# A change to a kernel

A Trainium2 kernel in raw Bass. Each change is traced through the code before it is run; then its result is given, and at the end why.

## The inputs

From the reference program:

~~~python
D_MODEL = 1024
BATCH = 1
SEQ = 1024
DEPTH = 1
GRID_W = 64
CTX_LEN = 256
D_RWKV = 512
D_CONV = 512
RWKV_HEAD = 64
RWKV_HEADS = D_RWKV // RWKV_HEAD
CONV_WIDTH = 3
LORA_W = 64
LORA_A = 64
LORA_G = 128
N_EXPERTS = 16
EC_CAPACITY = 2
D_EXPERT = 1024
NORM_EPS = 1e-6
GN_EPS = 64e-5
RWKV_COLS = 3 * D_RWKV + LORA_W + LORA_A + LORA_G
CONV_COLS = 3 * D_CONV
D_IN = RWKV_COLS + CONV_COLS
HEAD_DIM = 64
A_HEADS = D_MODEL // (2 * HEAD_DIM)
A_KV_HEADS = max(1, A_HEADS // 4)
A_WINDOW = 128
B_HEADS = D_MODEL // (2 * HEAD_DIM)
B_PATTERNS = ((128, 1), (512, 4), (2048, 16))
BLOCK = 128
ROPE_THETA = 10000.0
EPS = 1e-6
NEG = -1e30
A_WIDTH = A_HEADS * HEAD_DIM
A_KV_WIDTH = A_KV_HEADS * HEAD_DIM
B_WIDTH = B_HEADS * HEAD_DIM
MIX_WIDTH = A_WIDTH + B_WIDTH
IN_SPLITS = (A_WIDTH, A_KV_WIDTH, A_KV_WIDTH, A_WIDTH, B_WIDTH, B_WIDTH, B_WIDTH, B_WIDTH)
IN_WIDTH = sum(IN_SPLITS)
_drawn_inputs = setup_inputs
def setup_inputs(seed=0):
    out = dict(first_inputs(seed))
    for name, value in second_inputs(seed + 1).items():
        if name != "x":
            out[name + "_2"] = value
    return out
def setup_inputs(seed=0):
    import zlib
    import numpy as np
    out = dict(_drawn_inputs(seed))
    spreads = {}
    factors = {'c_ctx': 3.86,
     'norm1_g': 5.147,
     'norm2_g': 8.0,
     'w_lora_up': 22.987,
     'a0': 2.817,
     'k_k': 24.163,
     'k_a': 5.674,
     'gn_g': 64.0,
     'gn_b': 64.0,
     'final_g': 2.77,
     'norm_gain_2': 3.054,
     'q_norm_a_2': 8.0,
     'k_norm_a_2': 8.0,
     'sinks_a_2': 200.0,
     'q_norm_b_2': 8.0,
     'k_norm_b_2': 8.0}
    for name, (base, spread) in spreads.items():
        noise = np.random.default_rng([zlib.crc32(name.encode()), seed]).standard_normal(out[name].shape)
        drawn = base * np.exp(spread * noise) if base else spread * noise
        out[name] = __import__('jax').numpy.asarray(drawn.astype(out[name].dtype))
    for name, factor in factors.items():
        out[name] = (out[name] * factor).astype(out[name].dtype)
    return out
~~~

## The kernel

This version passes the check below. Parts that the changes do not touch are left out, as marked.

~~~python
from contextlib import ExitStack
import numpy as np
import concourse.bass as bass
from concourse import mybir
F32 = mybir.dt.float32
F32R = mybir.dt.float32r
U32 = mybir.dt.uint32
ALU = mybir.AluOpType
ACT = mybir.ActivationFunctionType
AX = mybir.AxisListType.X
P = 128
D = 1024
KT = D // P
T = 1024
TT = T // P
# ... lines 16 to 19 left out
C = 64
# ... lines 21 to 23 left out
HP = 4
NRW = 14
NE = 16
CAP = 128
SECOND = 32
# ... lines 29 to 34 left out
def _constants():
# ... lines 36 to 39 left out
    parts = {
        "ident": (p == j),
        "flip": (p + j == P - 1),
        "head": (p // C == j // C),
# ... lines 44 to 100 left out
def sb(nc, ctx, name, shape, dt=F32):
    return ctx.enter_context(nc.sbuf_tensor(name, shape, dt))
class Signals:
    def __init__(self, nc):
        self.nc, self.held = nc, []
    def new(self, name):
        self.held.append(self.nc.alloc_semaphore(name=name))
        return self.held[-1]
    def clear(self):
        self.nc.clear_and_free_semaphores(self.held)
        self.held = []
        self.nc.all_engine_barrier()
def sems(nc, signals, *names):
    return [signals.new(n) for n in names]
def ring_sems(nc, signals, name, n):
    return [signals.new(f"{name}{i}") for i in range(n)]
def phase_project(nc, g, ctx0):
    NB = 4
    NX = TA // P
    WR, SR, RR, MR = 2, 3, 4, 2
# ... lines 121 to 129 stand in the diff
    kept = [(n, j) for n, (kind, j) in enumerate(order) if kind == "rw" and j < 12]
    kept_no = {j: q for q, (n, j) in enumerate(kept)}
    HEADS = [n + 2 for n, (kind, j) in enumerate(order) if kind == "rw" and 4 <= j < 8]
    FIRST = order.index(("rw", 8))
    turns = {FIRST + 2 + j: j for j in range(HP)}
    BLOCKS_OF = (range(0, 4), range(4, 8), range(8, 10))
    with ExitStack() as ctx:
        with ExitStack() as early:
            ada = sb(nc, early, "ada_w_first", [P, NB, KT, 512])
            rest = sb(nc, early, "x_rest", [P, 4, D])
        hTh = sb(nc, ctx, "hT_hi", [P, KT, TA], F32R)
        hTl = sb(nc, ctx, "hT_lo", [P, KT, TA], F32R)
        sq = rest[:, 0, :]
        part = rest[:, 1, :].rearrange("p (r n) -> p r n", r=2)
        three = sb(nc, ctx, "x_rows", [P, 3, D])
        ss = sb(nc, ctx, "x_ss", [P, NX])
        rs = sb(nc, ctx, "x_rs", [P, NX])
        w = sb(nc, ctx, "w_in_ring", [P, WR, KT, P])
# ... lines 148 to 155 left out
        ksq, kn = work[:, RR + MR], work[:, RR + MR + 1]
# ... lines 157 to 160 left out
        xg_all = ksq
# ... lines 162 to 164 left out
        loaded, rows_t, cols, sig_ok, cond_ok = sems(nc, ctx0, "par_loaded", "par_turned", "par_cols", "par_sig", "par_cond")
        ada_in = ring_sems(nc, ctx0, "ada_in", NB)
        parts_ok, part_ok, summed, modded = sems(nc, ctx0, "ada_parts", "ada_part_taken", "ada_summed", "ada_done")
# ... lines 168 to 170 left out
        (sumsq, scaled, turned, put_v, put_a, ready, prod, copied, mixed, ksq_ok, khead, kk_ok, chain_v,
         khread, kcopied, rooted, kroot, h_hi, h_lo, w_hi, w_lo, vturned, vcopied) = sems(nc, ctx0, "pj_sumsq", "pj_scaled", "pj_turned", "pj_put_v", "pj_put_a", "pj_ready", "pj_prod",
# ... lines 173 to 185 left out
        def _(sp):
            def load_w(n):
                kind, j = order[n]
                if n >= WR:
                    sp.wait_ge(w_lo, n - WR + 1)
                at = column(kind, j)
                sp.dma_start(w[:, n % WR, :, :], win[:, :, at:at + P]).then_inc(w_l[n % WR], 16)
            sp.dma_start(g.const[:, :], g.i["consts"]).then_inc(loaded, 16)
            for name, k in ROWS:
                at = ROW_AT[name][0]
                sp.dma_start(prow[at:at + k, :], g.flat(name).rearrange("(r n) -> r n", n=P)).then_inc(loaded, 16)
            at = 0
            for name, k in ROWS2:
                sp.dma_start(prow2[at:at + k, :], g.flat(name).rearrange("(r n) -> r n", n=P)).then_inc(loaded, 16)
                at += k
            for i in range(NX):
                sp.dma_start(xin[i], ctx_v[i] if i < 2 else x_v[i - 2]).then_inc(x_in[i], 16)
            for b in range(NB):
                if b == NB - 1:
                    for n in range(WR):
                        load_w(n)
# ... lines 207 to 212 stand in the diff
            def store_values(j):
                pool.wait_ge(vcopied, 3 * j + 3)
                for a in range(2):
                    pool.dma_start(vt[j, :, :, a], turned_values(j).rearrange("p (i a c) -> p i a c", a=2, c=C)[:, :, a]).then_inc(vstored[j % 2], 16)
            for q, (n, j) in enumerate(kept):
                if n - 1 in turns:
                    store_values(turns[n - 1])
                pool.wait_ge(mixed, n + 1)
                pool.dma_start(scr[j // 4 + 1, j % 4], mix[:, q % MR, :].rearrange("p (c t) -> p c t", t=C)).then_inc(stored[q % MR], 16)
                if 4 <= j < 8:
                    pool.wait_ge(kk_ok, j - 3)
                    pool.dma_start(scr[0, j % 4], kn[:, :].rearrange("p (c t) -> p c t", t=C)).then_inc(stored[2], 16)
            for r in range(MR):
                pool.wait_ge(stored[r], 16 * (len(kept) // MR))
            pool.wait_ge(stored[2], 16 * 4)
            for r in range(2):
                pool.wait_ge(vstored[r], 32 * HP // 2)
        def split_w(act, n):
# ... lines 231 to 237 left out
        def _(act):
            at = sum(k for _, k in ROWS2)
            for n, name in enumerate(("w0", "a0", "k_a")):
# ... lines 241 to 271 left out
            for k in range(KT):
                for lo, hi, j in COLS:
                    last = act.activation(hTh[:, k, lo:hi], xT[:, k, lo:hi], ACT.Identity, scale=a1[:, k, j:j + 1], bias=g.mod[:, k, j:j + 1])
                if k % 2:
                    for lo, hi, j in COLS:
                        last = act.activation(xT[:, k, lo:hi], xT[:, k, lo:hi], ACT.Identity, scale=a1[:, k, j:j + 1], bias=g.mod[:, k, j:j + 1])
# ... lines 278 to 287 left out
            for n in range(NT):
                kind, j = order[n]
                if n - 1 in turns:
                    take_values(turns[n - 1], 2)
                act.wait_ge(prod, n + 1)
                if n >= RR:
                    act.wait_ge(mixed, n - RR + 1)
                a = 3 * (n % 2)
                if kind == "rw":
                    act.activation(raw[:, n % RR, 0:TC], g.ps[a][:, 0:TC], ACT.Copy)
                act.activation(raw[:, n % RR, TC:TC + 512], g.ps[a + 1][:, :], ACT.Copy)
                act.activation(raw[:, n % RR, TC + 512:TA], g.ps[a + 2][:, :], ACT.Copy).then_inc(copied, 1)
                if n + SR < NT:
                    split_w(act, n + SR)
                if n in HEADS:
                    for q, (lo, hi) in enumerate(THIRDS):
                        act.wait_ge(khread, 3 * HEADS.index(n) + q + 1)
                        act.activation(ksq[:, lo:hi], ksq[:, lo:hi], ACT.Sqrt).then_inc(kroot, 1)
# ... lines 306 to 311 stand in the diff
        @block.vector
        def _(dve):
            step = Chain(dve, chain_v)
            def split_lo(n):
                dve.wait_ge(w_hi, n + 1)
                if n == 0:
                    dve.wait_ge(turned, NX)
                dve.tensor_tensor(wl[:, n % SR, :, :], w[:, n % WR, :, :], wh[:, n % SR, :, :], ALU.subtract).then_inc(w_lo, 1)
            dve.memset(g.cond[:, :, :], 0.0).then_inc(cond_ok, 1)
            dve.wait_ge(rows_t, 2)
            dve.tensor_copy(g.pcol[:, :], g.ps[6][:, 0:NROWS]).then_inc(cols, 1)
            dve.tensor_copy(g.pcol2[:, :], g.ps[7][:, 0:48]).then_inc(cols, 1)
            dve.wait_ge(sig_ok, 1)
            dve.wait_ge(cond_ok, 1)
            dve.tensor_tensor(g.cond[:, :, 0:2].rearrange("p k j -> p j k"),
                              g.pcol2[:, 0:16].rearrange("p (j k) -> p j k", j=2),
                              sig[:, :].rearrange("p (j k) -> p j k", j=2), ALU.mult).then_inc(cond_ok, 1)
            dve.wait_ge(cols, 2)
# ... lines 330 to 359 left out
            for k in range(KT):
                dve.wait_ge(h_hi, k + 1)
                if k % 2 == 0:
                    for lo, hi, j in COLS:
                        last = dve.tensor_scalar(xT[:, k, lo:hi], xT[:, k, lo:hi], a1[:, k, j:j + 1], g.mod[:, k, j:j + 1], ALU.mult, ALU.add)
                    step(last)
                dve.tensor_tensor(hTl[:, k, :], xT[:, k, :], hTh[:, k, :], ALU.subtract).then_inc(h_lo, 1)
            for n in range(WR, SR):
                split_lo(n)
            def shift(n, j, dst):
                src = raw[:, n % RR, :]
                step(dve.tensor_scalar(dst, src, g.omu[:, j:j + 1], None, ALU.mult))
                s = src[:, TC:TA].rearrange("p (r c) -> p r c", c=GRID)
                d = dst[:, TC:TA].rearrange("p (r c) -> p r c", c=GRID)
                pairs = [(d[:, :, 1:], s[:, :, :-1]), (d[:, :, :-1], s[:, :, 1:]),
                         (d[:, 1:, :], s[:, :-1, :]), (d[:, :-1, :], s[:, 1:, :]),
                         (dst[:, 1:TC], src[:, 0:TC - 1]), (dst[:, 0:TC - 1], src[:, 1:TC])]
                for i, (o, f) in enumerate(pairs):
                    ins = dve.scalar_tensor_tensor(o, f, g.mus[:, j, i:i + 1], o, ALU.mult, ALU.add)
# ... lines 379 to 388 stand in the diff
                    step(dve.reciprocal(sl, sl))
                    last = dve.tensor_tensor(kn[:, lo:hi], kn[:, lo:hi], sl, ALU.mult)
# ... lines 391 to 396 stand in the diff
                    finish_key(HEADS.index(n))
                if kind == "rw":
                    dve.wait_ge(copied, n + 1)
                    slot = kept_no.get(j, 0) % MR
                    if j < 12 and kept_no[j] >= MR:
                        dve.wait_ge(stored[slot], 16 * (kept_no[j] // MR))
                        if 0 <= kept_no[j] - MR - kept_no[8] < HP:
                            dve.wait_ge(vturned, 3 * (kept_no[j] - MR - kept_no[8]) + 3)
                    dst = mix[:, slot, :] if j < 12 else g.lora[:, :] if j == 12 else xg_all[:, :]
                    shift(n, j, dst).then_inc(mixed, 1)
                    dve.wait_ge(mixed, n + 1)
                if kind == "rw" and 4 <= j < 8:
                    h = j - 4
                    if h >= 1:
                        dve.wait_ge(stored[2], 16 * h)
                    dve.tensor_scalar(kn[:, :], dst, g.p("k_k")[:, h:h + 1], None, ALU.mult).then_inc(ksq_ok, 1)
                    dve.wait_ge(ksq_ok, h + 1)
                elif kind == "rw" and j == 13:
                    dve.tensor_copy(g.xg[:, :], xg_all[:, TC:TA])
                elif kind == "u":
# ... lines 417 to 424 left out
                    dve.tensor_tensor(o, o, rb, ALU.mult).then_inc(mixed, 3)
        @block.tensor
        def _(pe):
# ... lines 428 to 454 left out
                for k in range(KT):
                    mm = pe.transpose(g.ps[2 * (i % 2) + k // 4][:, (k % 4) * P:(k % 4 + 1) * P],
                                      xin[i][:, k * P:(k + 1) * P], g.c("ident"))
                mm.then_inc(turned, 1)
            for b in range(NB + 1):
                if b < NB:
                    modulation(b)
                if b >= 1:
                    add_up(b - 1)
            pe.wait_ge(put_v, NX)
            pe.wait_ge(put_a, NX)
            def turn_values(j, i):
                q = 3 * j + i
                pe.wait_ge(mixed, FIRST + 1 + j)
                if q < 2:
                    pe.wait_ge(khread, 12)
                else:
                    pe.wait_ge(vcopied, q - 1)
# ... lines 473 to 478 stand in the diff
                if n >= 2:
                    pe.wait_ge(copied, n - 1)
                a = 3 * (n % 2)
                parts = ((wl, hTh), (wh, hTl), (wh, hTh))
# ... lines 483 to 488 stand in the diff
                        lhsT = lhs[:, n % SR, k, :]
                        at = dict(start=(k == 0 and p == 0), stop=(k == KT - 1 and p == 2))
                        if kind == "rw":
                            pe.matmul(g.ps[a][:, 0:TC], lhsT, rhs[:, k, 0:TC], **at)
# ... lines 493 to 506 stand in the diff
def phase_wkv(nc, g, ctx0):
    LV = range(1, len(LEVELS))
    LAST = LV[-1]
    NS = NCH
    NH = 2 * HP
    W = HP * C
    names = {
        "pe": ["g0", "g1", "g2", "g3"] + [f"{k}{l}" for l in LV for k in "ztd"] + ["r0", "u", "s"],
        "dve": ["g0", "g1", "g2", "g3"] + [f"w{l}" for l in LV] + ["s"],
        "act": ["e0", "e1", "e2", "e3"] + [f"{k}{l}" for l in LV[:-1] for k in "ty"] + ["a", f"t{LAST}", f"y{LAST}", "r0", "u"],
        "pool": ["key", "end", "b", "ai", "y0a", "y0"],
    }
    def at(engine, s, name):
        return s // 2 * len(names[engine]) + names[engine].index(name) + 1
    def th(s):
        return s // 2 + 1
    def chunk_of(s, d):
        return s if d == 0 else (NCC - 1 - s if s < NCC else NCH - 1 + NCC - s)
    def ny(s):
        return (s - NCC) // 2 + 1 if s >= NCC else 0
    def heads(ap):
        return ap.rearrange("p (h t) -> p h t", t=C)
    def inside(s):
# ... lines 530 to 536 stand in the diff
        group = []
        for q in range(2):
            v = Shared()
            v.chunk = sb(nc, ctx, f"chunk{q}", [P, 3, NH, C])
            v.feat = sb(nc, ctx, f"feat{q}", [P, 6, NH, C])
            v.sw, v.a, v.x, v.gx, v.pi, v.kd = (v.feat[:, i] for i in range(6))
            v.are = [sb(nc, ctx, f"are{q}{i}", [P, NH, 3, C]) for i in range(2)]
            v.end = [sb(nc, ctx, f"end{q}{i}", [P, NH]) for i in range(2)]
            v.bk = sb(nc, ctx, f"bkb{q}", [P, NH, 3, C])
            v.gram = [sb(nc, ctx, f"gram{q}{d}", [P, NH, 3, C]) for d in range(2)]
            v.uv = [sb(nc, ctx, f"uv{q}{d}", [P, NH, C]) for d in range(2)]
            v.sv = [sb(nc, ctx, f"sv{q}{d}", [P, NH, C]) for d in range(2)]
            v.ai, v.y, v.r0 = (sb(nc, ctx, f"{n}{q}", [P, NH, C]) for n in ("ai", "y", "r0"))
            v.t = sb(nc, ctx, f"t{q}", [P, HP, 2, C])
            v.w = sb(nc, ctx, f"w{q}", [P, 2, HP, C])
            v.B = [g.ps[4 * q + i] for i in range(4)]
            v.P, v.Q = v.B[0:2], v.B[2:4]
            group.append(v)
        chunk_in = ring_sems(nc, ctx0, "wk_chunk_in", 2)
        values_in = ring_sems(nc, ctx0, "wk_values_in", 2)
        pe_done = ring_sems(nc, ctx0, "wk_products", 2)
        dve_done = ring_sems(nc, ctx0, "wk_vector", 2)
        act_done = ring_sems(nc, ctx0, "wk_scalar", 2)
        pool_done = ring_sems(nc, ctx0, "wk_pool", 2)
        a_done = ring_sems(nc, ctx0, "wk_a_by_b", 2)
        a_taken = ring_sems(nc, ctx0, "wk_a_by_b_taken", 2)
        lora_done = ring_sems(nc, ctx0, "wk_logits", 2)
        logits_ok = ring_sems(nc, ctx0, "wk_logits_taken", 2)
        tanh_w = ring_sems(nc, ctx0, "wk_tanh_w", 2)
        tanh_a = ring_sems(nc, ctx0, "wk_tanh_a", 2)
        sums_ok = ring_sems(nc, ctx0, "wk_sums", 2)
        exp_done = ring_sems(nc, ctx0, "wk_exp", 2)
        ends_ok = ring_sems(nc, ctx0, "wk_ends", 2)
        ab_ok = ring_sems(nc, ctx0, "wk_features_ab", 2)
# ... lines 571 to 578 stand in the diff
            return ap.unsqueeze(2).to_broadcast([ap.shape[0], ap.shape[1], C])
        @block.sync
        def _(sp):
            def chunk(s):
                for d in range(2):
# ... lines 584 to 592 stand in the diff
                v = group[s % 2]
                if inside(s + 2):
                    sp.wait_ge(r_ok[s % 2], th(s))
                    chunk(s + 2)
                if s >= 2:
                    sp.wait_ge(pe_done[s % 2], at("pe", s - 2, "s"))
                    if ny(s - 2):
                        sp.wait_ge(y_done[s % 2], ny(s - 2))
                for d in range(2):
                    c = chunk_of(s, d)
                    for dst in (v.uv[d], v.sv[d]):
                        sp.dma_start(dst[HALVES[1 - d], :, :], heads(g.vt[c * C:(c + 1) * C, :])).then_inc(values_in[s % 2], 16)
        @block.gpsimd
        def _(pool):
            step = Chain(pool, chain_p)
            for d in range(2):
                ins = pool.memset(group[0].sv[d][HALVES[d], :, :], 0.0)
            ins.then_inc(zeroed, 1)
            pool.wait_ge(zeroed, 1)
            pool.wait_ge(halved, 1)
            eye = g.c("eye").unsqueeze(1)
            def fade(s):
# ... lines 615 to 620 left out
                ins.then_inc(fade_done, 1)
                pool.wait_ge(fade_done, s + 1)
# ... lines 623 to 627 left out
            def a_and_one(s):
                v = group[s % 2]
                pool.wait_ge(a_taken[s % 2], th(s))
                pool.tensor_tensor(v.ai[:, :, :], v.ai[:, :, :], eye.to_broadcast([P, NH, C]), ALU.add).then_inc(pool_done[s % 2], 1)
# ... lines 632 to 640 left out
            def end_block(s):
                v = group[s % 2]
                pool.wait_ge(ends_ok[s % 2], th(s))
                pool.tensor_tensor(v.are[s // 2 % 2][:, :, 2], eye.to_broadcast([P, NH, C]),
                                   over_tokens(v.end[s // 2 % 2][:, :]), ALU.mult).then_inc(pool_done[s % 2], 1)
                pool.wait_ge(pool_done[s % 2], at("pool", s, "end"))
            def first_inverse(s, name):
                v, lo = group[s % 2], 0 if name == "y0a" else HP
                pool.wait_ge(dve_done[s % 2], at("dve", s, "g1" if name == "y0a" else "g3"))
                for d in range(2):
                    ins = pool.tensor_tensor(v.y[HALVES[d], lo:lo + HP], v.gram[d][HALVES[d], lo:lo + HP, 0],
                                             eye[HALVES[d]].to_broadcast([C, HP, C]), ALU.add)
                ins.then_inc(pool_done[s % 2], 1)
                pool.wait_ge(pool_done[s % 2], at("pool", s, name))
            for h in TURNS:
                if inside(h - 1):
                    fade(h - 1)
                if inside(h + 1):
                    second_b(h + 1)
                    a_and_one(h + 1)
                if inside(h + 2):
                    key(h + 2)
                    end_block(h + 2)
                if inside(h + 1):
                    first_inverse(h + 1, "y0a")
# ... lines 666 to 672 stand in the diff
                act.wait_ge(pe_done[s % 2], at("pe", s, f"t{l}"))
                act.activation(v.t[:, :, :, :].rearrange("p j d t -> p (j d t)"), v.Q[0][:, :], ACT.Copy).then_inc(act_done[s % 2], 1)
            def inverse(s, l):
                v = group[s % 2]
                act.wait_ge(pe_done[s % 2], at("pe", s, f"d{l}"))
                for i in range(2):
                    ins = act.activation(v.y[:, i::2, :], heads(v.Q[i][:, 0:W]), ACT.Copy)
                ins.then_inc(act_done[s % 2], 1)
            def end_columns(s, p):
                v = group[s % 2]
                act.wait_ge(dve_done[s % 2], at("dve", s, f"g{p}"))
                banks = v.P if p % 2 else v.Q
                for d in range(2):
                    ins = act.activation(v.gram[d][:, 2 * p:2 * p + 2, 2],
                                         banks[d][:, 0:6 * C].rearrange("p (h a t) -> p h a t", h=2, a=3)[:, :, 2], ACT.Copy)
                ins.then_inc(act_done[s % 2], 1)
            def take_r0(s):
                v = group[s % 2]
# ... lines 691 to 704 left out
            def decay_rate(s):
                v = group[s % 2]
                act.wait_ge(logits_ok[s % 2], th(s))
                step(act.activation(v.sw, v.sw, ACT.Tanh, scale=0.5))
                act.activation(v.sw, v.sw, ACT.Identity, bias=g.c("one")).then_inc(tanh_w[s % 2], 1)
            def learning_rate(s):
                v = group[s % 2]
                act.activation(v.a, v.a, ACT.Tanh, scale=0.5).then_inc(tanh_a[s % 2], 1)
# ... lines 713 to 761 left out
        def _(dve):
# ... lines 763 to 766 left out
            def mark(ins):
                chain.n += 1
                ins.then_inc(chain_v, 1)
# ... lines 770 to 786 left out
            def a_by_b(s):
                v = group[s % 2]
                dve.wait_ge(a_done[s % 2], th(s))
                dve.tensor_tensor(v.ai[:, :, :], heads(v.B[3][:, :]), g.c("turn").unsqueeze(1).to_broadcast([P, NH, C]),
                                  ALU.mult).then_inc(a_taken[s % 2], 1)
            def new_state(s):
                v, n = group[s % 2], group[(s + 1) % 2]
                dve.wait_ge(pe_done[s % 2], at("pe", s, "s"))
                dve.wait_ge(fade_done, s + 1)
# ... lines 796 to 808 left out
            def logits(s):
                v = group[s % 2]
                dve.wait_ge(lora_done[s % 2], th(s))
                for kind, dst in enumerate((v.sw, v.a)):
                    ins = dve.tensor_tensor(dst, heads(v.Q[kind][:, :]), over_tokens(g.unit(kind)), ALU.add)
                ins.then_inc(logits_ok[s % 2], 1)
            def sums(s):
# ... lines 816 to 818 left out
                dve.wait_ge(chain_v, n)
                dve.tensor_tensor(v.x[0:C], v.pi[0:C], v.sw[0:C], ALU.subtract)
                n = mark(dve.tensor_tensor(v.x[C:P], over_tokens(v.pi[C:P, :, C - 1]), v.pi[C:P], ALU.subtract))
                dve.wait_ge(chain_v, n)
# ... lines 823 to 843 left out
            def feature_b(s):
                v = group[s % 2]
                dve.wait_ge(chain_v, sw_no[s])
                dve.scalar_tensor_tensor(v.bk[:, :, 0], v.chunk[:, 0], -0.5, v.sw, ALU.mult, ALU.mult).then_inc(ab_ok[s % 2], 1)
            mark(dve.tensor_scalar(ka[:, :], g.unit(2), 0.5, None, ALU.mult))
            dve.tensor_scalar(oka[:, :], g.unit(2), -0.5, 1.0, ALU.mult, ALU.add).then_inc(halved, 1)
            dve.wait_ge(zeroed, 1)
            dve.wait_ge(halved, 1)
# ... lines 852 to 891 left out
        def _(pe):
            def r0(s):
# ... lines 894 to 898 left out
                for n in range(NH):
# ... lines 900 to 902 left out
            def solve(s):
                v = group[s % 2]
                pe.wait_ge(act_done[s % 2], at("act", s, "r0"))
                for n in range(NH):
# ... lines 907 to 909 left out
            def carry(s):
                v = group[s % 2]
                pe.wait_ge(act_done[s % 2], at("act", s, "u"))
                for n in range(NH):
# ... lines 914 to 916 left out
            def outputs(s):
                v = group[s % 2]
                places = [(HP * half + j, HALVES[half], slice(j * C, (j + 1) * C)) for j in range(HP) for half in range(2)]
                for i, (n, rows, cols) in enumerate(places):
                    for d in range(2):
                        pe.matmul(v.B[d][rows, cols], v.sv[d][HALVES[d], n], v.are[s // 2 % 2][HALVES[d], n, 1], start=(i < 2), stop=False)
                for i, (n, rows, cols) in enumerate(places):
                    for d in range(2):
                        mm = pe.matmul(v.B[d][rows, cols], v.uv[d][:, n], v.gram[d][:, n, 1], start=False, stop=(i >= NH - 2))
                mm.then_inc(y_done[s % 2], 1)
            def products(s):
                v = group[s % 2]
                pe.wait_ge(ab_ok[s % 2], th(s))
                for n in range(NH):
# ... lines 931 to 954 left out
            def logits(s):
                v = group[s % 2]
                if s >= 2:
                    pe.wait_ge(dve_done[s % 2], at("dve", s - 2, "g2"))
                    pe.wait_ge(act_done[s % 2], at("act", s - 2, "e2"))
                for half in range(2):
                    for j in range(HP):
                        n, c0 = HP * half + j, (2 * j + half) * C
                        for d in range(2):
                            c = chunk_of(s, d) * C
                            for k in range(2):
                                mm = pe.matmul(v.Q[k][HALVES[d], n * C:(n + 1) * C], up[HALVES[k], d, c0:c0 + C], g.lora[HALVES[k], c:c + C],
# ... lines 967 to 978 left out
                            mm = pe.matmul(v.P[d][HALVES[par], j * C:(j + 1) * C], v.ai[HALVES[d], 2 * j + par], v.y[HALVES[d], 2 * j + par],
                                           start=True, stop=True)
                mm.then_inc(pe_done[s % 2], 1)
            def turned(s, l):
                v = group[s % 2]
                if l == 1 and inside(s + 2):
                    pe.wait_ge(logits_ok[s % 2], th(s + 2))
                for j in range(HP):
                    mm = pe.transpose(v.Q[0][:, j * P:(j + 1) * P], v.y[:, 2 * j:2 * j + 2].rearrange("p j t -> p (j t)"), g.c("ident"))
                mm.then_inc(pe_done[s % 2], 1)
            def join(s, l):
                v = group[s % 2]
                pe.wait_ge(act_done[s % 2], at("act", s, f"t{l}"))
                pe.wait_ge(dve_done[s % 2], at("dve", s, f"w{l}"))
                for j in range(HP):
                    for d in range(2):
                        for par in range(2):
# ... lines 996 to 1003 stand in the diff
                    z(h, 1)
                    turned(h, 1)
                if inside(h - 1):
                    r0(h - 1)
                if inside(h):
                    join(h, 1)
                if inside(h - 1):
                    solve(h - 1)
                if inside(h + 1):
                    products(h + 1)
                if inside(h):
                    z(h, 2)
                    turned(h, 2)
                if inside(h - 1):
                    carry(h - 1)
                if inside(h):
                    join(h, 2)
                if inside(h - 1) and h - 1 >= NCC:
# ... lines 1022 to 1047 left out
def phase_heads_out(nc, g, ctx0, blocks):
# ... lines 1049 to 1056 left out
    for q, kind in enumerate(kinds):
        seq[kind, seen.get(kind, 0)] = q
        seen[kind] = seen.get(kind, 0) + 1
    with ExitStack() as ctx:
        up = sb(nc, ctx, "lora_up2", [P, HP * P])
# ... lines 1062 to 1074 left out
        multiplied, taken_part, summed, taken, row_in = sems(
            nc, ctx0, "ada_multiplied", "ada_part_taken2", "ada_summed2", "ada_taken_second", "ada_row_in")
        adaw = g.i["ada_w"].rearrange("l (k p) n -> p (l k) n", p=P)
        loaded, chain_v = sems(nc, ctx0, "ho_loaded", "ho_chain")
# ... lines 1079 to 1081 left out
        lora_ok, xg_ok, picked, a_read, kk_ok, squared, inverted, raised, rks_ok, shifted = sems(
# ... lines 1083 to 1099 left out
        def _(sp):
# ... lines 1101 to 1109 left out
            for d in range(2):
                sp.dma_start(up[C * d:C * d + C, :], g.i["a_lora_up"][0, d]).then_inc(loaded, 16)
# ... lines 1112 to 1115 left out
            for dst, at in ((g.g1, 2 * D), (g.g2, 5 * D)):
# ... lines 1117 to 1125 left out
        def _(pe):
# ... lines 1127 to 1152 left out
            def rates(i):
# ... lines 1154 to 1156 left out
                for d in range(2):
                    half = slice(C * d, C * d + C)
                    pe.matmul(g.ps[bank(f"a{d}", i)][:, :], up[half, hp * P:(hp + 1) * P],
                              g.lora[half, TC + q * HALF:TC + (q + 1) * HALF], start=True, stop=True).then_inc(done["a"], 1)
# ... lines 1161 to 1164 left out
            def spread(i):
# ... lines 1166 to 1169 left out
                pe.matmul(into("bonus", i)[:, :], g.c("head"), tok(rks, i), start=True, stop=True).then_inc(done["bonus"], 1)
            for i in range(NP_):
                pe.matmul(into("mean", i)[:, :], g.c("head"), tok(g.yT, i), start=True, stop=True).then_inc(done["mean"], 1)
            pe.wait_ge(picked, HP + 3)
            into("var", 0)
            for i, (hp, q) in enumerate(pieces):
# ... lines 1176 to 1202 left out
        def _(act):
# ... lines 1204 to 1229 left out
            act.activation(g.lora[0:C, TC:TA], g.lora[C:P, TC:TA], ACT.Copy).then_inc(lora_ok, 1)
# ... lines 1231 to 1253 left out
        def _(dve):
            step = Chain(dve, chain_v)
# ... lines 1256 to 1266 left out
            def take(b):
                dve.wait_ge(summed, b + 1)
                if blocks[b] in ROWS_OF:
                    dst = (g.g1 if blocks[b] < 6 else g.g2)[:, ROWS_OF[blocks[b]] * 512:(ROWS_OF[blocks[b]] + 1) * 512]
# ... lines 1271 to 1287 left out
            for hp in range(HP):
                dve.tensor_copy(pick[:, hp, 2 * hp:2 * hp + 2], g.c("head")[:, 0:P:C]).then_inc(picked, 1)
# ... lines 1290 to 1320 left out
def phase_mix_out(nc, g, ctx0):
    with ExitStack() as ctx:
# ... lines 1323 to 1334 left out
        rw = sb(nc, ctx, "router", [P, KT, NE])
        aff = sb(nc, ctx, "aff", [P, TT, NE])
        mx = sb(nc, ctx, "aff_max", [P, TT])
        w_hi, w_lo, m_hi, m_lo, rw_in, chain_v, chain_a = sems(
# ... lines 1339 to 1342 left out
        prod, x1_ok, sumsq, xn_ok, turned, h2_ok, logit, ex_ok, shifted, aff_ok, aff_t = sems(
# ... lines 1344 to 1355 left out
        def _(sp):
            sp.dma_start(rw[:, :, :], g.i["router_w"].rearrange("l (k p) n -> p (l k) n", p=P)).then_inc(rw_in, 16)
# ... lines 1358 to 1379 left out
        def _(pe):
# ... lines 1381 to 1387 left out
            def route(t):
# ... lines 1389 to 1391 left out
                for k in range(KT):
                    mm = pe.matmul(g.ps[6][:, t * NE:(t + 6) * NE], h2[:, t % 2, k, :],
                                   rw[:, k, :].unsqueeze(1).to_broadcast([P, 6, NE]), start=(k == 0), stop=(k == KT - 1))
                mm.then_inc(logit, 1)
            for t in range(TT):
# ... lines 1397 to 1399 left out
                for k in range(KT):
                    if t == 0:
                        pe.wait_ge(w_lo, k + 1)
                    for p, (lhs, rhs) in enumerate(((ml, wh), (mh, wl), (mh, wh))):
# ... lines 1404 to 1415 left out
            for t in range(TT):
                lo, rows = (t, NE) if t < TT // 2 else (t - 2, SECOND + NE)
                mm = pe.transpose(g.ps[t // 4][0:rows, (t % 4) * P:(t % 4 + 1) * P],
                                  aff[:, lo:t + 1, :].rearrange("p t e -> p (t e)"), g.c("ident"))
            mm.then_inc(aff_t, 1)
        @block.scalar
        def _(act):
# ... lines 1423 to 1433 left out
            for t in range(TT):
                act.wait_ge(x1_ok, t + 1)
                act.activation(sq[:, :], x1[:, t % 2, :], ACT.Square, accum_out=ss[:, t:t + 1]).then_inc(chain_a, 1)
                act.wait_ge(chain_a, t + 1)
# ... lines 1438 to 1450 left out
        def _(dve):
            step = Chain(dve, chain_v)
# ... lines 1453 to 1487 left out
def phase_experts(nc, g, ctx0):
# ... lines 1489 to 1492 left out
    for e in range(NE):
        loads += [(kind, e, h) for kind in ("gate", "up") for h in range(PARTS)]
# ... lines 1495 to 1497 left out
    place = {x: n for n, x in enumerate(loads)}
    with ExitStack() as ctx:
# ... lines 1500 to 1519 left out
        (w_read, hi_ok, lo_ok, xs_t, xs_put, xs_hi, xs_ok, sig, gs, hid_ok, hid_t, hid_hi, hidT_ok, o_ok, added, top, top_t, later, flipped, picked, chain_v) = sems(
# ... lines 1521 to 1526 left out
        src = {"gate": g.i["exp_w_gate"], "up": g.i["exp_w_up"], "down": g.i["exp_w_down"]}
        tasks = {}
        for e in range(NE):
            tasks[after("gate", e)] = ("gate", e)
            tasks[after("up", e)] = ("up", e)
            tasks[after("down", e)] = ("down", e)
        @block.sync
        def _(sp):
            for n, (kind, e, h) in enumerate(loads):
# ... lines 1536 to 1560 left out
        def _(pe):
# ... lines 1562 to 1577 left out
            def product(kind, e, bank, lhs_hi, lhs_lo):
                for h in range(PARTS):
                    n = place[kind, e, h]
                    pe.wait_ge(lo_ok, n + 1)
                    for k in range(PART):
                        kk = h * PART + k
                        for p, (lhs, wide) in enumerate(((lhs_lo, wh[:, n % RH]), (lhs_hi, wl[:, n % RH]), (lhs_hi, wh[:, n % RH]))):
# ... lines 1585 to 1596 left out
            for e in range(NE + 1):
                if e < NE:
# ... lines 1599 to 1602 left out
                    product("up", e, 4, xsh, xsl)
# ... lines 1604 to 1614 left out
        def _(act):
# ... lines 1616 to 1633 left out
            for n in range(1, len(loads) + 1):
# ... lines 1635 to 1641 left out
                if kind == "up" and e + 1 < NE:
                    put_xs(e + 1)
                turned = 0 if (kind, e) == ("up", 0) else e + 1 if kind == "down" and e + 1 < NE else -1
# ... lines 1645 to 1652 left out
        def _(dve):
            step = Chain(dve, chain_v)
# ... lines 1655 to 1679 left out
            value, index = g.ps[6][:, 0:NE], g.ps[6][:, NE:2 * NE]
            dve.tensor_tensor(taken[:, :], halves[:, 0, 0], value, ALU.is_ge)
            step(dve.scalar_tensor_tensor(offset[:, :], halves[:, 0, 1], -float(T // 2), index, ALU.add, ALU.subtract))
            dve.tensor_tensor(g.valsT[:, :], halves[:, 0, 0], value, ALU.max)
            step(dve.tensor_tensor(offset[:, :], offset[:, :], taken[:, :], ALU.mult))
            step(dve.scalar_tensor_tensor(offset[:, :], index, float(T // 2), offset[:, :], ALU.add, ALU.add))
# ... lines 1686 to 1688 left out
            for n in range(1, len(loads) + 1):
# ... lines 1690 to 1697 left out
                if kind == "up":
# ... lines 1699 to 1706 left out
                if kind == "down":
# ... lines 1708 to 1710 left out
                    for q in range(2):
                        s = slice(q * 512, (q + 1) * 512)
                        last = dve.scalar_tensor_tensor(o[:, e % 2, s], g.ps[6 + q][:, :], g.valsT[:, e:e + 1], g.g2[:, s], ALU.mult, ALU.mult)
                    last.then_inc(o_ok, 1)
                turned = 0 if (kind, e) == ("up", 0) else e + 1 if kind == "down" and e + 1 < NE else -1
# ... lines 1716 to 1722 left out
def phase_second_project(nc, g, ctx0):
# ... lines 1724 to 1730 left out
    with ExitStack() as ctx:
# ... lines 1732 to 1757 left out
        rows_in, h_out, rooted, ok, rooted2, scaled, turned, h_hi, h_lo, chain_a = sems(
# ... lines 1759 to 1761 left out
        w_hi, w_lo, released = sems(nc, ctx0, "sp_w_hi", "sp_w_lo", "sp_w_read")
        (tab_in, gain_in, prod, squared, hroot, hsum, taken, rot, rturned, rput, chain_v, sig_ok) = sems(
# ... lines 1764 to 1772 left out
        rot_no = {x: i for i, x in enumerate(rots)}
        gates = [(n, t) for n, t in tiles if BLOCKS[n][2] in ("ga", "gb")]
        gate_no = {x: i for i, x in enumerate(gates)}
# ... lines 1776 to 1786 left out
        def _(sp):
            sp.dma_start(x[0], x_v[0]).then_inc(x_in[0], 16)
            for q, (blk, k) in enumerate(pieces):
# ... lines 1790 to 1795 left out
                if q == WR - 1:
                    sp.dma_start(rope[:, :, :, :], g.i["rope"].rearrange("p (t q c) -> p t q c", t=TT, q=4)).then_inc(tab_in, 16)
                    for i, name in enumerate(("q_norm_a_2", "k_norm_a_2", "q_norm_b_2", "k_norm_b_2")):
                        sp.dma_start(gains[:, i, :], g.i[name].to_broadcast([P, HD])).then_inc(gain_in, 16)
        @block.gpsimd
        def _(pool):
# ... lines 1802 to 1817 left out
            for q, (blk, k) in enumerate(pieces):
# ... lines 1819 to 1837 left out
        def _(pe):
# ... lines 1839 to 1856 left out
            for m, (n, t) in enumerate(tiles):
# ... lines 1858 to 1866 left out
                for k in range(KT):
# ... lines 1868 to 1870 left out
                    for p, (lhs, rhs) in enumerate(((hTl, wh), (hTh, wl), (hTh, wh))):
# ... lines 1872 to 1885 left out
        def _(act):
# ... lines 1887 to 1890 left out
            def store_gate(i):
                n, t = gates[i]
                act.wait_ge(taken, tiles.index((n, t)) + 1)
# ... lines 1894 to 1896 left out
            def root(t, j):
# ... lines 1898 to 1900 left out
                act.activation(xn[t % 2], x[t % HT], ACT.Square, accum_out=ss[:, j, t:t + 1]).then_inc(chain_a, 1)
                root.n += 1
                act.wait_ge(chain_a, root.n)
# ... lines 1904 to 1931 left out
            for m, (n, t) in enumerate(tiles):
# ... lines 1933 to 1966 left out
        def _(dve):
            step = Chain(dve, chain_v)
# ... lines 1969 to 1976 left out
            def low(t):
                dve.wait_ge(h_hi, t + 1)
                for i in range(2):
                    hi, lo = (h[:, 4 * i:4 * i + 4, :] for h in parts_of(t))
                    last = dve.tensor_tensor(lo, g.ps[6 + i][:, :].rearrange("p (k t) -> p k t", t=P), hi, ALU.subtract)
# ... lines 1982 to 1994 left out
            for m, (n, t) in enumerate(tiles):
# ... lines 1996 to 2048 left out
def phase_second_attend(nc, g, ctx0):
    pairs = [(0, hp, t) for hp in range(AH // 2) for t in range(TT)] + [(1, hp, t) for t in range(TT) for hp in range(BH // 2)]
    NPAIR = len(pairs)
    with ExitStack() as ctx:
# ... lines 2053 to 2061 left out
        (loaded, sunk, qk, part, maxed, exped, pturned, pcopied_v, pcopied_a, pv, chain_v, out_ok, normed) = sems(
# ... lines 2063 to 2066 left out
        def keys(i):
            b, hp, t = pairs[i // 2]
            lo = 0 if b else max(0, t - 1)
            return lo, t + 1 - lo
# ... lines 2071 to 2089 left out
        def _(pe):
            def score(p):
                b, hp, t = pairs[p]
                lo, n = keys(2 * p)
                if p >= 1:
                    pe.wait_ge(maxed, 2 * p)
                for j, (c0, c1) in enumerate(parts(2 * p)):
                    for side in range(2):
# ... lines 2098 to 2100 left out
                        mm = pe.matmul(g.ps[2 * side + j][:, 0:c1 - c0], q, k[:, lo * P + c0:lo * P + c1], start=True, stop=True)
                mm.then_inc(qk, 1)
            def turn(i):
                lo, n = keys(i)
# ... lines 2105 to 2111 left out
            def value(p):
                b, hp, t = pairs[p]
                lo, n = keys(2 * p)
# ... lines 2115 to 2118 left out
                for j in range(n):
                    for side in range(2):
                        h = 2 * hp + side
                        v = g.vb[:, lo + j, h * HD:(h + 1) * HD] if b else g.va[:, lo + j, h // (AH // AKV) * HD:(h // (AH // AKV) + 1) * HD]
# ... lines 2123 to 2135 left out
        def _(act):
# ... lines 2137 to 2146 left out
            def copy(i):
# ... lines 2148 to 2151 left out
                lo = 0 if c == n else c
                if lo < 4:
                    act.activation(pT[:, i % 4, lo:min(n, 4), :].rearrange("p k t -> p (k t)"), g.ps[4][:, lo * P:min(n, 4) * P], ACT.Copy).then_inc(pcopied_a, 1)
# ... lines 2155 to 2163 left out
        def _(dve):
            step = Chain(dve, chain_v)
# ... lines 2166 to 2170 left out
            def soft(i):
                b, hp, t = pairs[i // 2]
                lo, n = keys(i)
# ... lines 2174 to 2182 left out
                for j, (c0, c1) in enumerate(cuts):
# ... lines 2184 to 2222 left out
def phase_second_out(nc, g, ctx0):
    with ExitStack() as ctx:
# ... lines 2225 to 2232 left out
        w_hi, w_lo, m_hi, m_lo, prod, ok = sems(
# ... lines 2234 to 2255 left out
        def _(pe):
            for t in range(TT):
# ... lines 2258 to 2260 left out
                for k in range(KT):
                    if t == 0:
                        pe.wait_ge(w_lo, k + 1)
                    for p, (lhs, rhs) in enumerate(((ml, wh), (mh, wl), (mh, wh))):
# ... lines 2265 to 2301 left out
def phase_second(nc, g, signals):
    with ExitStack() as ctx:
        g.mixT = sb(nc, ctx, "mixT", [P, KT, T])
        with ExitStack() as heads:
# ... lines 2306 to 2315 left out
            phase_second_project(nc, g, signals)
            g.wraw2 = sb(nc, heads, "w_out2_raw", [P, 3, D])
            g.w_out2_in = ring_sems(nc, signals, "so_w_in", 3)
            phase_second_attend(nc, g, signals)
        phase_second_out(nc, g, signals)
def build(nc, args, out):
# ... lines 2322 to 2340 left out
    with ExitStack() as ctx:
        g.ps = [ctx.enter_context(nc.psum_tensor(f"bank{b}", [P, 512], F32)) for b in range(8)]
# ... lines 2343 to 2347 left out
        g.a2 = sb(nc, ctx, "a2", [P, KT])
        g.valsT = sb(nc, ctx, "valsT", [P, NE])
        g.idxT = sb(nc, ctx, "idxT", [P, NE], U32)
        g.omu = sb(nc, ctx, "omu", [P, NRW])
        g.mus = sb(nc, ctx, "mus", [P, NRW, 6])
        def c(name):
            at, n = CONST_AT[name]
            return g.const[:, at:at + n]
        def p(name):
            at, n = ROW_AT[name]
            return g.pcol[:, at:at + n]
        def unit(n):
            return g.pcol2[:, 24 + 8 * n:32 + 8 * n]
        g.c, g.p, g.unit = c, p, unit
        lasting = Signals(nc)
        g.gates_out = ring_sems(nc, lasting, "gates_stored", 2)
        g.out_done = ring_sems(nc, lasting, "out_done", 3)
        signals = Signals(nc)
# ... lines 2366 to 2371 stand in the diff
                g.xg = sb(nc, mid, "xg", [P, T])
                phase_project(nc, g, signals)
                g.yT = sb(nc, mid, "yT", [P, HP, T])
                phase_wkv(nc, g, signals)
                signals.clear()
                g.g1 = sb(nc, mid, "g1_row", [P, D])
                g.wraw = sb(nc, mid, "w_out_raw", [P, 3, D])
                g.w_out_in = ring_sems(nc, signals, "mo_w_in", 3)
                phase_heads_out(nc, g, signals, range(4, 12))
                phase_mix_out(nc, g, signals)
            signals.clear()
            phase_experts(nc, g, signals)
        signals.clear()
        phase_second(nc, g, signals)
_INS = ['x', 'c', 'ctx', 'c_ctx', 'ada_w', 'ada_b', 'norm1_g', 'norm2_g', 'w_in', 'shift_mu', 'w0', 'w_lora_up', 'a0',
        'a_lora_up', 'k_k', 'k_a', 'r_k', 'g_lora_up', 'gn_g', 'gn_b', 'conv_w', 'w_out', 'router_w', 'exp_w_gate',
        'exp_w_up', 'exp_w_down', 'final_g', 'norm_gain_2', 'w_in_2', 'q_norm_a_2', 'k_norm_a_2', 'sinks_a_2',
        'q_norm_b_2', 'k_norm_b_2', 'w_out_2']
# ... lines 2390 to 2405 left out
~~~

## The check

Each version is built for the chip and then run in the instruction-level simulator with its race detector on. The run must end, and the outputs must be finite and agree with the reference within bounds. A version can fail by a data race, a semaphore race, a deadlock, NaN or inf, wrong values, a read of memory that it has not written, or a refusal by the build. The simulator fills memory that was never written with NaN and refuses most reads of bytes that still belong to an earlier tile.

## Change 1, to the kernel above

~~~diff
--- before.py
+++ after.py
@@ -121,9 +121,10 @@
     THIRDS = ((0, 512), (512, 1024), (1024, TA))
     order = []
     order.append(("rw", 0))
-    for i in range(4):
+    for i in range(3):
         order += [("rw", 4 + i), ("b", i), ("c", i), ("u", i)]
-    order += [("rw", j) for j in (8, 9, 10, 11, 1, 2, 3, 13, 12)]
+    order += [("rw", j) for j in (7, 8, 9, 10, 11, 1, 2, 3, 12, 13)]
+    order += [("b", 3), ("c", 3), ("u", 3)]
     def column(kind, j):
         return j * P if kind == "rw" else NRW * P + "bcu".index(kind) * 512 + j * P
     NT = len(order)
@@ -207,6 +208,9 @@
                 sp.dma_start(ada[:, b, :, :], adaw[:, :, b * 512:(b + 1) * 512]).then_inc(ada_in[b], 16)
             for n in range(WR, NT):
                 load_w(n)
+            for d in range(2):
+                sp.dma_start(g.lora_up[0:64, d, :], g.i["w_lora_up"][0, d]).then_inc(g.up_in, 16)
+                sp.dma_start(g.lora_up[64:128, d, :], g.i["a_lora_up"][0, d]).then_inc(g.up_in, 16)
         @block.gpsimd
         def _(pool):
             vt = g.vt.rearrange("(i p) (a j c) -> j p i a c", p=P, a=2, j=HP)
@@ -306,6 +310,9 @@
                 if n in turns:
                     take_values(turns[n], 0)
                     take_values(turns[n], 1)
+                if n - 2 == order.index(("rw", 12)):
+                    act.wait_ge(mixed, n - 1)
+                    act.activation(g.lora[0:64, :], g.lora[0:64, :], ACT.Tanh)
                 if kind == "rw" and 4 <= j < 8:
                     act.wait_ge(ksq_ok, j - 3)
                     act.activation(ksq[:, :], kn[:, :], ACT.Square).then_inc(kcopied, 1)
@@ -379,10 +386,11 @@
                     if i < 5:
                         step(ins)
                 return ins
-            def finish_key(h):
+            def take_key(h):
                 for q, (lo, hi) in enumerate(THIRDS):
                     dve.wait_ge(khead, 3 * h + q + 1)
                     dve.tensor_scalar(ksq[:, lo:hi], g.ps[6 + q % 2][:, 0:hi - lo], 1e-24, None, ALU.max).then_inc(khread, 1)
+            def finish_key(h):
                 for q, (lo, hi) in enumerate(THIRDS):
                     sl = ksq[:, lo:hi]
                     dve.wait_ge(kroot, 3 * h + q + 1)
@@ -391,6 +399,8 @@
                 last.then_inc(kk_ok, 1)
             for n in range(NT):
                 kind, j = order[n]
+                if n in HEADS:
+                    take_key(HEADS.index(n))
                 if n + SR < NT:
                     split_lo(n + SR)
                 if n in HEADS:
@@ -473,6 +483,14 @@
                 for m, b in enumerate(BLOCKS_OF[i]):
                     mm = pe.transpose(g.ps[6 + q % 2][:, m * P:(m + 1) * P], mix[:, kept_no[8 + j] % MR, b * P:(b + 1) * P], g.c("ident"))
                 mm.then_inc(vturned, 1)
+            def key_sums(h, thirds):
+                pe.wait_ge(kcopied, h + 1)
+                for q in thirds:
+                    lo, hi = THIRDS[q]
+                    if 3 * h + q >= 2:
+                        pe.wait_ge(khread, 3 * h + q - 1)
+                    pe.matmul(g.ps[6 + q % 2][:, 0:hi - lo], g.c("head"), ksq[:, lo:hi],
+                              start=True, stop=True).then_inc(khead, 1)
             for n in range(NT):
                 kind, j = order[n]
                 pe.wait_ge(w_lo, n + 1)
@@ -483,6 +501,8 @@
                 for k in range(KT):
                     if n == 0:
                         pe.wait_ge(h_lo, k + 1)
+                    if n in HEADS and k in (2, 6):
+                        key_sums(HEADS.index(n), (0, 1) if k == 2 else (2,))
                     if k == KT // 2 and n - 1 in turns:
                         turn_values(turns[n - 1], 2)
                     for p, (lhs, rhs) in enumerate(parts):
@@ -493,14 +513,6 @@
                         pe.matmul(g.ps[a + 1][:, :], lhsT, rhs[:, k, TC:TC + 512], **at)
                         mm = pe.matmul(g.ps[a + 2][:, :], lhsT, rhs[:, k, TC + 512:TA], **at)
                 mm.then_inc(prod, 1)
-                if n in HEADS:
-                    h = HEADS.index(n)
-                    pe.wait_ge(kcopied, h + 1)
-                    for q, (lo, hi) in enumerate(THIRDS):
-                        if 3 * h + q >= 2:
-                            pe.wait_ge(khread, 3 * h + q - 1)
-                        pe.matmul(g.ps[6 + q % 2][:, 0:hi - lo], g.c("head"), ksq[:, lo:hi],
-                                  start=True, stop=True).then_inc(khead, 1)
                 if n in turns:
                     turn_values(turns[n], 0)
                     turn_values(turns[n], 1)
@@ -530,7 +542,7 @@
         return 0 <= s < NS
     HALVES = (slice(0, C), slice(C, P))
     with ExitStack() as ctx:
-        up = sb(nc, ctx, "lora_up", [P, 2, NH * C])
+        up = g.lora_up
         ka = sb(nc, ctx, "half_k_a", [P, NH])
         oka = sb(nc, ctx, "one_less_half_k_a", [P, NH])
         faded = sb(nc, ctx, "faded", [P, NH, C])
@@ -571,8 +583,8 @@
         r_ok = ring_sems(nc, ctx0, "wk_features_r", 2)
         y_done = ring_sems(nc, ctx0, "wk_y", 2)
         y_taken = ring_sems(nc, ctx0, "wk_y_taken", 2)
-        up_in, zeroed, tanh_ok, halved, fade_done, chain_v, chain_a, chain_p = sems(
-            nc, ctx0, "wk_up_in", "wk_zeroed", "wk_lora_tanh", "wk_halved", "wk_faded", "wk_chain", "wk_chain_a", "wk_chain_p")
+        zeroed, halved, fade_done, chain_v, chain_a, chain_p = sems(
+            nc, ctx0, "wk_zeroed", "wk_halved", "wk_faded", "wk_chain", "wk_chain_a", "wk_chain_p")
         block = ctx.enter_context(nc.Block())
         TURNS = range(-3, NS + 1)
         def over_tokens(ap):
@@ -584,9 +596,6 @@
                     for half in range(2):
                         sp.dma_start(group[s % 2].chunk[HALVES[d], :, HP * half:HP * half + HP, :],
                                      g.rkv[chunk_of(s, d), HALVES[half], 0:3]).then_inc(chunk_in[s % 2], 16)
-            for d in range(2):
-                sp.dma_start(up[0:64, d, :], g.i["w_lora_up"][0, d]).then_inc(up_in, 16)
-                sp.dma_start(up[64:128, d, :], g.i["a_lora_up"][0, d]).then_inc(up_in, 16)
             chunk(0)
             chunk(1)
             for s in range(NS):
@@ -666,7 +675,6 @@
                     first_inverse(h + 1, "y0")
         @block.scalar
         def _(act):
-            act.activation(g.lora[0:64, :], g.lora[0:64, :], ACT.Tanh).then_inc(tanh_ok, 1)
             step = Chain(act, chain_a)
             def turned(s, l):
                 v = group[s % 2]
@@ -996,8 +1004,7 @@
                             mm = pe.matmul(v.Q[par][HALVES[d], j * C:(j + 1) * C], v.t[HALVES[par], j, d], v.w[HALVES[par], d, j],
                                            start=True, stop=True)
                 mm.then_inc(pe_done[s % 2], 1)
-            pe.wait_ge(up_in, 64)
-            pe.wait_ge(tanh_ok, 1)
+            pe.wait_ge(g.up_in, 64)
             pe.wait_ge(zeroed, 1)
             for h in TURNS:
                 if inside(h):
@@ -2366,6 +2373,8 @@
         with ExitStack() as first:
             g.g2 = sb(nc, first, "g2_row", [P, D])
             g.affT = sb(nc, first, "affT", [SECOND + NE, T // 2])
+            g.lora_up = g.g2[:, :].rearrange("p (d n) -> p d n", d=2)
+            (g.up_in,) = sems(nc, signals, "wk_up_in")
             with ExitStack() as mid:
                 g.bT = sb(nc, mid, "bT", [P, 4, T])
                 g.lora = sb(nc, mid, "lora", [P, TA])
~~~

### Trace

**1. Hunks.**
- `order` moves b3/c3/u3 to the end and puts rw12 before rw13.
- SP adds four DMAs into `g.lora_up`, each adding 16 to `g.up_in`.
- ACT adds an in-place Tanh on `g.lora[0:64]` inside the project loop.
- DVE splits `take_key` out of `finish_key` and runs it before `split_lo`.
- PE moves the key sums (banks 6 and 7) inside the k loop at k = 2 and 6.
- wkv takes `up = g.lora_up` and drops its own tensor, its DMAs, its Tanh and `tanh_ok`. It waits on `g.up_in`.
- The build aliases `g.lora_up` onto `g.g2` and makes the semaphore.

**2. New order.** n=0 rw0; 1 rw4, 2-4 b0 c0 u0; 5 rw5, 6-8; 9 rw6, 10-12; 13 rw7; 14-17 rw8-11; 18-20 rw1-3; 21 rw12; 22 rw13; 23-25 b3 c3 u3. NT is 26, every column once. HEADS is 3, 7, 11, 15. FIRST is 14. turns is {16:0, 17:1, 18:2, 19:3}. `kept_no` is 0:0, 4:1, 5:2, 6:3, 7:4, 8:5, 9:6, 10:7, 11:8, 1:9, 2:10, 3:11, as before.

**3. Does the count of `mixed` still match?** An rw adds 1 and a u adds 3, so `mixed` is n+1 after each rw and each u. After rw8 it is 15, equal to `FIRST + 1 + 0` in `turn_values`. At the tail, ACT waits `n - RR + 1`: 20, 21, 22 for n=23, 24, 25, all supplied by rw tiles up to n=21. u3 ends at 26. No wait asks for a value that arrives only with its own successor.

**4. Key sums, first trip (n=3).** PE enters with `w_lo` 4 (DVE n=0) and `copied` 2 (ACT n=1). At k=2 it waits `kcopied` 1, from ACT n=1. At k=6 it waits `khread` 1. Can DVE reach that? DVE n=1 needs `copied` 2, and DVE n=2 runs `split_lo(5)`, fed by ACT n=2, which needs only `prod` 3. DVE n=3 now starts with `take_key(0)`, ahead of `split_lo(6)`, whose `w_hi` 7 comes from ACT n=3 and so from `prod` 4. Had the split stayed first, PE at k=6 would wait on DVE, DVE on ACT, and ACT on PE. The moved call breaks that cycle. ACT then has `prod` 4, splits, waits `khread` 1..3, and gives `kroot`.

**5. Last key (n=15), now beside rw9.** PE waits `kcopied` 4: ACT n=13 Square, after `ksq_ok` 4 from DVE n=13. Then `khread` 10 needs DVE past n=14 (rw8): `copied` 15, and `stored[1]` 32 from pool q=1 and q=3, the latter needing only `mixed` 10. Pool q=2 needs `kk_ok` 2 and q=3's store precedes its `kk_ok` 3 wait. DVE n=15 later waits `stored[0]` 48, from q=4, whose mix store precedes its wait on `kk_ok` 4. No cycle appears.

**6. Banks 6 and 7.** For h=1, q=0 the wait is `khread` 2, though bank 6 was last used by third 2 of h=0, which needs 3. Is that a collision? `kcopied` 2 follows `ksq_ok` 2, which DVE issues after `take_key(0)`. `take_key`'s reads must have finished before Square overwrites ksq: ACT Sqrt waited `khread` 3 earlier in its own queue. Closed. The other accumulation groups live in banks 0-5, so start=True in 6 or 7 clears none of their bits; the Trainium skill's PSUM page limits that clear to the written bank.

**7. Value turns.** At n=16 PE runs turns 0 and 1 after `mixed` 15 and `khread` 12 (DVE n=15's `take_key`). Turn 2 is at PE n=17, k=4, with `vcopied` 1 from ACT n=16. DVE n=16 (kept 7, since 7-2-5=0) waits `vturned` 3, which needs PE n=17: `w_lo` 18 was given at DVE n=14 and `copied` 16 at ACT n=15. Progress holds. Pool's `n - 1 in turns` meets 17, 18, 19, 20, all kept tiles, so all four values are stored. The memory behind `turned_values` is left out; no verdict rests on it.

**8. rw12 then rw13.** rw13 writes `xg_all`, which is ksq. The last ACT access is the n=15 Sqrt, awaited through `kroot`; PE's last read is awaited through `khead` 12. The copy to `g.xg` follows `dve.wait_ge(mixed, n + 1)`, value 23. The u body is mostly left out. u3 runs on DVE after that copy on the same engine.

**9. Tanh.** It runs at n=23: `act.wait_ge(mixed, n - 1)` is 22, exactly rw12's final shift instruction at n=21. Earlier shift instructions are each awaited through `step`. Rows 0:64 and all TA columns are written by then. No printed DVE line touches `g.lora` later in the phase. Does wkv's PE read see it without `tanh_ok`? The Tanh is in project's block and PE reads in the next `nc.Block()`. In the kernel before the change rw12 came last, and rows 64:128 of `g.lora`, written by DVE, crossed the same boundary with no semaphore, so the block end must order both; the printed kernel does not show its body. The Tanh is applied once, since wkv's is removed.

**10. `g.lora_up`.** g2 is [128, 1024] and the view is [128, 2, 512]; NH*C is 512, so shape and dtype agree. Four DMAs fill both halves for d=0 and 1 and add 64, and `pe.wait_ge(g.up_in, 64)` requires the full total. The DMA page of the Trainium skill says that only a full count proves landing when transfers share a semaphore, and 64 is full. No `signals.clear()` stands between project and wkv, so the count survives. Later writes into g2 are in heads_out, after wkv's block and `signals.clear()` with its barrier. Heads_out uses its own `lora_up2`. The DMAs come after `load_w(25)`, which needs `w_lo` 24 and is met at DVE n=20.

**11. Space and names.** The private up tensor of 4096 B per partition goes away and nothing new is allocated. One semaphore fewer is held. The removed waits are `up_in`, replaced, and `tanh_ok`, covered in step 9. ACT's `Chain` in wkv starts after the removed Tanh, so its counts stay.

**12. Weighing.** No certain fault was found. The riskiest new access is PE's wkv read of the tanh'd `g.lora`, closed by the block boundary after `act.wait_ge(mixed, n - 1)`. The nearest deadlock, PE k=6 against DVE, is closed by `take_key` standing before `split_lo`. The remaining doubt lies in left-out buffers behind `turned_values` and the u body. The forecast is a pass.

Verdict before the run: it passes the check (chance of passing: 84 in 100).

### Result

The version passed the check.

## Why change 1 passed

A near version deadlocked:

~~~text
DeadlockException: Deadlock detected!
simulate(): machine quiescent with 47 timeline(s) still parked — deadlock:
  core 0 I-142: parked on SemWait { wait: SyncWait { sync_type: semaphore, id: 145, ant_name: Some("pj_kk"), wait_mode: sem_ge_imm, wait_value: Some(1), wait_reg: None }, receive_overhead_ns: 8 }
  core 0 I-1492: parked on SemWait { wait: SyncWait { sync_type: semaphore, id: 147, ant_name: Some("pj_khread"), wait_mode: sem_ge_imm, wait_value: Some(1), wait_reg: None }, receive_overhead_ns: 29 }
[cut]
~~~

From that version to this one:

~~~diff
--- before.py
+++ after.py
@@ -387,8 +387,9 @@
                         step(ins)
                 return ins
-            def finish_key(h):
+            def take_key(h):
                 for q, (lo, hi) in enumerate(THIRDS):
                     dve.wait_ge(khead, 3 * h + q + 1)
                     dve.tensor_scalar(ksq[:, lo:hi], g.ps[6 + q % 2][:, 0:hi - lo], 1e-24, None, ALU.max).then_inc(khread, 1)
+            def finish_key(h):
                 for q, (lo, hi) in enumerate(THIRDS):
                     sl = ksq[:, lo:hi]
@@ -399,4 +400,6 @@
             for n in range(NT):
                 kind, j = order[n]
+                if n in HEADS:
+                    take_key(HEADS.index(n))
                 if n + SR < NT:
                     split_lo(n + SR)
~~~

The place most easily broken is the key sum inside PE's k loop. At n=3, k=6, `pe.wait_ge(khread, 3 * h + q - 1)` asks for 1, and the tile's `prod` increment comes only after that loop.

In the near version the reads that raise `khread` sat in `finish_key`, behind `split_lo(n + SR)`. With SR = 3, `split_lo(6)` waits `w_hi` 7. ACT supplies that through `split_w(act, n + SR)` in its turn n=3, after `act.wait_ge(prod, n + 1)`, value 4. So PE waited on DVE, DVE on ACT and ACT on PE.

The message shows `pj_khread` parked at 1, likely PE's wait, and `pj_kk` parked at 1, likely Pool's wait on the first `kk_ok`, which follows from the stall.

Here `take_key(HEADS.index(n))` stands before `split_lo(n + SR)`. Its waits are on `khead` only, and PE issues thirds 0 and 1 at k=2, before it waits. In the kernel before the change, PE's key sums followed `mm.then_inc(prod, 1)`, so `prod` was already given and the same DVE order was harmless. The deciding rule comes from the code: on an in-order queue, a wait must not stand ahead of the work that the party it depends on is waiting for.

The trace in hindsight. The forecast was right. Step 4 decided it: it ran n=3 with `khread` 1, `w_hi` 7 and `prod` 4, and named the cycle that the near version then hit. Step 9 rested on the order between two `nc.Block()` bodies, which is not printed. Step 7 left the memory behind `turned_values` open, and step 8 the u body. The pass settles these three for the simulator's checks on this version; the chip was not run.

To carry over. When work is moved inside a loop whose closing increment feeds another engine, trace every wait it brings along back through the other queues, and check that no step that satisfies one of them stands behind a wait for that same increment.
